# A change to a kernel

A Trainium2 kernel in raw Bass. Each change is traced through the code before it is run; then its result is given, and at the end why.

## The inputs

From the reference program:

~~~python
D_MODEL = 1024
BATCH = 1
SEQ = 512
DEPTH = 2
DEC_BATCH = 1
DEC_SEQ = 32
PAST_LEN = 512
CHUNK = 64
Q_BLOCK = 128
HEAD_DIM = 64
FOX_HEADS = 8
DIFF_HEADS = 4
RWKV_HEADS = 8
FOX_W = FOX_HEADS * HEAD_DIM
DIFF_W = DIFF_HEADS * 2 * HEAD_DIM
RWKV_W = RWKV_HEADS * HEAD_DIM
BRANCH_W = 512
N_BRANCH = 3
DECAY_LORA = 64
AAA_LORA = 64
GATE_LORA = 128
RWKV_IN = 3 * RWKV_W + DECAY_LORA + AAA_LORA + GATE_LORA
ROT_DIM = HEAD_DIM // 4
ROPE_THETA = 500000.0
N_MEM = 256
XATTN_HEADS = 4
XATTN_HEAD_DIM = 128
XATTN_W = XATTN_HEADS * XATTN_HEAD_DIM
FFN_HIDDEN = -(-8 * D_MODEL // (3 * 256)) * 256
IN_SPLITS = (FOX_W, FOX_W, FOX_W, FOX_HEADS, DIFF_W, DIFF_W, DIFF_W, RWKV_IN, N_BRANCH * D_MODEL)
IN_WIDTH = sum(IN_SPLITS)
RWKV_SPLITS = (RWKV_W, RWKV_W, RWKV_W, DECAY_LORA, AAA_LORA, GATE_LORA)
FORGET_BIAS_MEAN = 2.0
RMS_EPS = 1e-6
RWKV_GN_EPS = 64e-5
kernel_name = 'hybrid_fox_diff_rwkv7_stream_step'
~~~

The reference program's inputs, by name, type and shape:

~~~text
x_prompt: float32 [1, 512, 1024]
x_sample: float32 [1, 32, 1024]
mem_prompt: float32 [1, 256, 1024]
cache_fox_k: float32 [2, 1, 512, 8, 64]
cache_fox_v: float32 [2, 1, 512, 8, 64]
cache_fox_logf: float32 [2, 1, 512, 8]
cache_diff_k: float32 [2, 1, 512, 4, 2, 64]
cache_diff_v: float32 [2, 1, 512, 4, 128]
state_rwkv: float32 [2, 1, 8, 64, 64]
state_rwkv_shift: float32 [2, 1, 1792]
cache_mem_k: float32 [2, 1, 256, 4, 128]
cache_mem_v: float32 [2, 1, 256, 4, 128]
norm_mix_pre: float32 [2, 1024]
norm_mix_post: float32 [2, 1024]
w_in: float32 [2, 1024, 7944]
fox_forget_bias: float32 [2, 8]
diff_lambda: float32 [2, 4, 64]
diff_subln: float32 [2, 128]
rwkv_mu: float32 [2, 1792]
rwkv_w0: float32 [2, 512]
rwkv_w2: float32 [2, 64, 512]
rwkv_a0: float32 [2, 512]
rwkv_a2: float32 [2, 64, 512]
rwkv_g2: float32 [2, 128, 512]
rwkv_kk_scale: float32 [2, 512]
rwkv_ka: float32 [2, 512]
rwkv_rk: float32 [2, 8, 64]
rwkv_ln_gain: float32 [2, 512]
rwkv_ln_bias: float32 [2, 512]
w_branch: float32 [2, 3, 512, 1024]
w_out: float32 [2, 1024, 1024]
norm_x_pre: float32 [2, 1024]
norm_x_post: float32 [2, 1024]
norm_mem: float32 [2, 1024]
w_xq: float32 [2, 1024, 512]
w_xkv: float32 [2, 1024, 1024]
w_xo: float32 [2, 512, 1024]
norm_ffn_pre: float32 [2, 1024]
norm_ffn_post: float32 [2, 1024]
w_ffn_in: float32 [2, 1024, 5632]
w_ffn_out: float32 [2, 2816, 1024]
~~~

## The kernel

This version passes the check below. Parts that the changes do not touch are left out, as marked.

~~~python
from contextlib import ExitStack
import math
import numpy as np
import concourse.bass as bass
from concourse import mybir
F32 = mybir.dt.float32
BF16 = mybir.dt.bfloat16
F32R = mybir.dt.float32r
ACT = mybir.ActivationFunctionType
ALU = mybir.AluOpType
AX = mybir.AxisListType
ds = bass.ds
D_MODEL, SEQ, DEPTH, DEC_SEQ, PAST = 1024, 512, 2, 32, 512
CHUNK, HEAD_DIM, FOX_HEADS, DIFF_HEADS, RWKV_HEADS = 64, 64, 8, 4, 8
# ... lines 15 to 21 left out
HT = T // 2
KM = D_MODEL // P
TP = 9 * CHUNK
# ... lines 25 to 87 left out
def constants():
# ... lines 89 to 103 left out
    put("mdiff", np.where(k // CHUNK <= q // CHUNK, 0.0, -1e30))
# ... lines 105 to 109 left out
    put("reset", (np.arange(TP) % CHUNK != 0)[None, :])
# ... lines 111 to 122 left out
def build_program(nc, A, C_const, C_rope, O):
    (y_prompt, y_sample, p_fox_k, p_fox_v, p_fox_logf, p_diff_k, p_diff_v, p_state, p_shift, p_mem_k, p_mem_v,
     s_fox_k, s_fox_v, s_fox_logf, s_diff_k, s_diff_v, s_state, s_shift) = O
    proj_d = nc.dram_tensor("proj_scratch", (R_END, T), F32).ap()
    gate_d = nc.dram_tensor("gate_scratch", (3 * D_MODEL, T), F32).ap()
    dcum_d = nc.dram_tensor("dcum_scratch", (2, FOX_HEADS, T + PAST), F32).ap()
    with ExitStack() as ctx:
        def sb(name, shape, dt=F32):
            return ctx.enter_context(nc.sbuf_tensor(name, shape, dt))
        def twins(name, shape):
            at = -(-nc.sbuf_base // 32) * 32
            t = sb(name, shape)
            return t, nc.alloc_sbuf_tensor_at(name + "_r", shape, F32R, offset=at)
        def sem(name):
            return ctx.enter_context(nc.semaphore(name))
        xT = sb("xT", [P, KM, T])
        hT, hTR = twins("hT", [P, KM, T])
        ring = sb("ring", [P, RING, 8, P])
        WHI = sb("WHI", [P, 2, 8, P], F32R)
        WLO = sb("WLO", [P, 2, 8, P], F32R)
        brT, brTR = twins("brT", [P, 12, T])
        CB = sb("CB", [P, NCONST])
        identb = sb("identb", [P, P], BF16)
        mfoxb = sb("mfoxb", [P, P], BF16)
        mdiffb = sb("mdiffb", [P, P], BF16)
        ones = sb("ones", [P, P])
        VT = sb("VT", [P, P])
        small = sb("small", [P, 64])
        eps = sb("eps", [P, 4])
        lam4 = sb("lam4", [P, 4, HEAD_DIM])
        lamp = sb("lamp", [P, 2, HEAD_DIM])
        VR = sb("VR", [P, P])
        PLF = sb("PLF", [P, 4, 8])
        NU = 26000
        U, UR = twins("U", [P, NU])
        PS = ctx.enter_context(nc.psum_tensor("PS", [P, 8, 512], F32))
        def const(name):
            return CB[:, _c[name][0]:_c[name][1]]
        def vec(name, i):
            return VT[:, _v[name] + i:_v[name] + i + 1]
        def bank_on(b):
            return PS[:, b:min(b + 2, 8), :].rearrange("p a n -> p (a n)")
        def diff_scores(p, c):
# ... lines 166 to 171 stand in the diff
            at = [start]
            def carve(*dims, of=U):
                n = int(np.prod(dims))
                v = of[:, at[0]:at[0] + n]
                at[0] += n
                assert at[0] <= NU, at[0]
                if len(dims) == 1:
                    return v
                names = " ".join("abc"[:len(dims)])
                return v.rearrange(f"p ({names}) -> p {names}", **{"abc"[i]: d for i, d in enumerate(dims)})
            return carve
        cv = carver(0)
        SQ, RS = cv(KM, T), cv(T)
        xtok = cv(5, D_MODEL)
        FOX_BUF = 2 * T + 2 * (T + PAST) + 2 * T + 2 * (4 + 9 + 5) * HEAD_DIM
        cv = carver(FOX_BUF)
        EST = cv(4, T)
        AF = cv(T)
        DC = cv(T + PAST)
        LFT = cv(5, 8)
        LFX = cv(T + PAST)
        NDC = cv(T + PAST)
        TZ = cv(2, T)
        ONES = cv(SEQ)
        PAST_IN = FOX_BUF + 5 * T + 3 * (T + PAST) + 40 + 2 * T + SEQ
        HH = carver(NU - KM * T)(KM, T, of=UR)
        cv = carver(0)
        FQ, FK, FVR, FPK, FVT, FKT = ([], [], [], [], [], [])
        for _ in range(2):
            FQ.append(cv(2, T))
            FK.append(cv(2, T + PAST))
            FVR.append(cv(2, T))
            FPK.append(cv(2, 4, HEAD_DIM))
            FVT.append(cv(2, 9, HEAD_DIM))
            FKT.append(cv(2, 5, HEAD_DIM))
        cv = carver(max(PAST_IN, 2 * FOX_BUF))
        FP, FPT = cv(3, T), cv(6, 5 * P)
        FST = cv(3, 4)
        ESTL = carver(NU - KM * T - 4 * HT)(4, HT)
        cv = carver(0)
# ... lines 212 to 214 left out
        for h in range(2):
            if h == 1:
                cv = carver(FOX_BUF)
            DQ.append(cv(T))
            DK.append(cv(T + PAST))
            DVR.append(cv(T))
            DPK.append(cv(4, P))
            DVT.append(cv(9, P))
            DKT.append(cv(5, P))
# ... lines 224 to 231 left out
        LO = carver(3 * TP + 5 * TP + 9 * 4 * CHUNK + 36 * CHUNK * 2 + 18 * CHUNK)(12, T)
# ... lines 233 to 235 left out
        KR = cv(9, 2 * CHUNK)
        BE, KH = cv(9, CHUNK), cv(9, CHUNK)
        WGA = cv(3, 2, 3 * 2 * CHUNK)
        WG = [WGA[:, g].rearrange("p i (c n) -> p i c n", c=3) for g in range(3)]
        RTMP = WGA.rearrange("p g i n -> p (g i n)").rearrange("p (a n) -> p a n", a=4)
        NT = [cv(2, 3 * 2 * CHUNK).rearrange("p i (c n) -> p i c n", c=3) for _ in range(3)]
        MM = [cv(2, 3 * CHUNK).rearrange("p i (c n) -> p i c n", c=3) for _ in range(3)]
        PL = [[cv(3, CHUNK) for _ in range(12)] for _ in range(3)]
        DCOL = cv(9)
        XS = cv(2, CHUNK)
        ST = cv(12, CHUNK)
# ... lines 247 to 251 left out
        Yx = Kx
        cv = carver(KM * T + T)
        YT, YL = cv(KM, T), carver(KM * T + T)(KM, T, of=UR)
# ... lines 255 to 300 left out
        fx_scaled, fx_scores, fx_max, fx_exp, fx_norm, fx_turned, fx_put, fx_out, fx_evac = (
            sem("fx_" + n) for n in ("scaled", "scores", "max", "exp", "norm", "turned", "put", "out", "evac"))
# ... lines 303 to 305 left out
        (df_rot, df_rotated, df_scores, df_max, df_exp, df_comb, df_turned, df_put, df_out, df_sq, df_sum, df_rs,
         df_evac) = (sem("df_" + n) for n in ("rot", "rotated", "scores", "max", "exp", "comb", "turned", "put",
                                             "out", "sq", "sum", "rs", "evac"))
        lo_loaded, lo_mixed, lo_act, lo_done, lo_evac_act, lo_evac_dve, lo_stored = (
            sem("lo_" + n) for n in ("loaded", "mixed", "act", "done", "evac_act", "evac_dve", "stored"))
        (rw_loaded, rw_in, rw_sum, rw_clip, rw_exps, rw_chain, rw_state, rw_final, rw_fin, rw_stored) = (
            sem("rw_" + n) for n in ("loaded", "in", "sum", "clip", "exps", "chain", "state", "final", "fin",
                                     "stored"))
        rp_y, rp_mean, rp_yc, rp_sq, rp_var, rp_rs, rp_done = (
            sem("rp_" + n) for n in ("y", "mean", "yc", "sq", "var", "rs", "done"))
        rw_mm, rw_ev, rw_eva = ([sem(f"rw_{n}{g}") for g in range(3)] for n in ("mm", "ev", "eva"))
        xa_loaded, xa_stored, xa_scores, xa_max, xa_exp, xa_norm, xa_turned, xa_put, xa_out, xa_evac = (
            sem("xa_" + n) for n in ("loaded", "stored", "scores", "max", "exp", "norm", "turned", "put", "out",
                                     "evac"))
# ... lines 320 to 341 left out
        def _(sp):
# ... lines 343 to 351 left out
            for l in range(DEPTH):
# ... lines 353 to 368 left out
                def branch_loads():
# ... lines 370 to 436 left out
                    for p in range(RWKV_HEADS // 2):
# ... lines 438 to 442 left out
                        for h in range(2):
                            r = slice(64 * h, 64 * h + 64)
                            load(ST[r, 11, :],
# ... lines 446 to 448 left out
                        for i, t in enumerate((LWx, Ax)):
# ... lines 450 to 486 left out
                for v, j in enumerate(IN_ORDER):
# ... lines 488 to 506 left out
                for j in range(8):
                    k = 0
                    for part, kn in enumerate(FFO_SPLIT):
# ... lines 510 to 512 left out
            for b in range(5):
                sp.wait_ge(*((end_put, 5 + b // 2 + 1) if b % 2 == 0 else (end_put2, b // 2 + 1)))
                to = y_prompt[0, b * P:(b + 1) * P, 512:] if b < 4 else y_sample[0, :, 512:]
                sp.dma_start(to, otok[0:P if b < 4 else DEC_SEQ, b, 512:]).then_inc(far_half, 16)
            sp.wait_ge(far_half, 6 * 16)
        @block.tensor
        def _(pe):
# ... lines 520 to 584 left out
            def dense_split(l, g, q, v, rhs, first=True, last=True, it=0, per=0, per_v=None, need=None, exact=False,
# ... lines 586 to 590 left out
                for k in range(kn):
# ... lines 592 to 597 left out
                    terms = ((whi, xhi), (whi, xlo), (wlo, xhi)) + (((wlo, xlo),) if exact else ())
                    for n, (w, x) in enumerate(terms):
                        for h in range(2):
                            ins = mm(PS[:, 2 * q + h, 0:HT], w, half(x, h), start=(first and k == 0 and n == 0),
                                     stop=(last and k == kn - 1 and n == len(terms) - 1))
                ins.then_inc(tile_done if last else part_used, 1)
            def dense_first(l, g, v, rhs, need, sums=None):
# ... lines 605 to 607 left out
                for k0 in range(0, KM, step):
# ... lines 609 to 611 left out
                    for j in range(2):
                        for k in range(k0, k0 + step):
                            whi, wlo = (w[:, (v + j) % 2, k, :] for w in (WHI, WLO))
                            xhi, xlo = rhs(k)
                            for n, (w, x) in enumerate(((whi, xhi), (whi, xlo), (wlo, xhi))):
# ... lines 617 to 625 left out
            for l in range(DEPTH):
# ... lines 627 to 647 left out
                def late(s):
# ... lines 649 to 654 left out
                    for k in range(k0, k0 + 4):
                        xhi, xlo = of_h_split(k)
                        whi, wlo = (w[:, v % 2, k, :] for w in (WHI, WLO))
                        for i, (w, x) in enumerate(((whi, xhi), (whi, xlo), (wlo, xhi))):
# ... lines 659 to 665 left out
                for it in range(FOX_HEADS // 2):
# ... lines 667 to 723 left out
                    def fox_values(tiles):
# ... lines 725 to 728 left out
                        heads = [(h, slice(64 * h, 64 * h + 64), FPT[:, FOX_SLOT[k], :]) for h, k in enumerate(tiles)]
# ... lines 730 to 755 left out
                for it in range(DIFF_HEADS // 2):
                    g = l * 2 + it
                    for h in range(2):
# ... lines 759 to 762 left out
                        for i, src in enumerate((DQ[h], DK[h])):
# ... lines 764 to 796 left out
                        def scores(p):
# ... lines 798 to 800 left out
                            maps = [(c, slice(64 * c, 64 * c + 64), 2 * c if i == 4 else 2 * ((p + 1) % 2) + c) for c in range(2)]
# ... lines 802 to 860 left out
                def gate(q, h, k0=0, k1=8, it=0):
# ... lines 862 to 866 left out
                    for k in range(k0, k1):
                        xhi, xlo = of_h_split(k)
                        whi, wlo = (w[:, v % 2, k, :] for w in (WHI, WLO))
                        for i, (w, x) in enumerate(((whi, xhi), (whi, xlo), (wlo, xhi))):
# ... lines 871 to 882 left out
                for p in range(4):
                    c = slice(p * P, (p + 1) * P)
                    if p > 0:
                        pe.wait_ge(lo_evac_act, l * 12 + 3 * p - 1)
                    for s in range(2):
                        for i, r in enumerate((slice(0, 64), slice(64, 128))):
# ... lines 889 to 900 left out
                for it in range(RWKV_HEADS // 4):
                    for p in range(2):
# ... lines 903 to 917 left out
                        halves = (slice(0, 64), slice(64, 128))
                        eye = const("stack")[:, 0:64]
                        for r in halves:
                            ins = mm(PS[r, 5, 256:320], ST[r, 11, :], eye[r], start=True, stop=True)
                        ins.then_inc(rw_state, 1)
                        both(q0 + 2, it)
                        def three(gr, bank, at, step, pairs):
                            for c in range(3):
                                for n, (w, x) in enumerate(pairs):
                                    w_c, x_c = w(c), x(c)
                                    cols = slice(at + step * c, at + step * c + x_c.shape[-1])
                                    for r in (slice(0, 64), slice(64, 128)):
# ... lines 930 to 932 left out
                        def stage(s, gr):
                            X1, KA, HTt, X2, Ao, Vt, Kt, P4, Q8, M2, rt, Mst = (
                                (lambda c, a=a: a[:, c, :]) for a in PL[gr])
                            W, Y, WY, Bt, GB = (lambda c: WG[gr][:, 0, c, 0:64], lambda c: WG[gr][:, 0, c, 64:128],
                                                lambda c: WG[gr][:, 0, c, :], lambda c: WG[gr][:, 1, c, 0:64],
                                                lambda c: WG[gr][:, 1, c, :])
                            GTt = lambda c: WG[gr][:, 1, c, 64:128]
                            N2, Z, NZ, T2, Q4 = (lambda c: NT[gr][:, 0, c, 0:64], lambda c: NT[gr][:, 0, c, 64:128],
                                                 lambda c: NT[gr][:, 0, c, :], lambda c: NT[gr][:, 1, c, 0:64],
                                                 lambda c: NT[gr][:, 1, c, 64:128])
                            M, Mt = lambda c: MM[gr][:, 0, c, :], lambda c: MM[gr][:, 1, c, :]
                            ch = lambda c: 3 * gr + c
                            B, K, A, AR = (lambda c: BE[:, ch(c), :], lambda c: KH[:, ch(c), :],
                                           lambda c: KR[:, ch(c), 0:CHUNK], lambda c: KR[:, ch(c), :])
                            V = lambda c: Vx[:, CHUNK * ch(c):CHUNK * ch(c) + CHUNK]
                            st = lambda c: const("stack")[:, 0:64]
                            b0, b1 = 2 * gr, 2 * gr + 1
                            pe.wait_ge(rw_ev[gr], g * 12 + s)
                            if s > 1:
                                pe.wait_ge(rw_eva[gr], g * 11 + s - 1)
                            if s == 1:
                                three(gr, b0, 0, 128, [(B, AR)])
                                ins = three(gr, b1, 0, 128, [(K, AR)])
                            if s == 2:
                                three(gr, b0, 0, 64, [(A, B)])
                                three(gr, b0, 192, 64, [(V, st)])
                                three(gr, b1, 0, 64, [(A, st)])
                                ins = three(gr, b1, 192, 64, [(B, st)])
                            if s == 3:
                                three(gr, b0, 0, 64, [(KA, Vt)])
                                three(gr, b0, 192, 64, [(K, st)])
                                three(gr, b1, 0, 64, [(X2, X1)])
                                ins = three(gr, b1, 192, 64, [(X1, X2)])
                            if s == 4:
                                three(gr, b0, 0, 128, [(T2, NZ)])
                                ins = three(gr, b1, 0, 64, [(N2, T2)])
                            if s == 5:
                                three(gr, b0, 0, 64, [(Q4, Z)])
                                ins = three(gr, b1, 0, 64, [(P4, Q4)])
                            if s == 6:
                                ins = three(gr, b0, 0, 64, [(Q8, Z)])
                            if s == 7:
                                three(gr, b0, 0, 64, [(Ao, Z)])
                                three(gr, b0, 192, 64, [(Z, Ao)])
                                ins = three(gr, b1, 0, 128, [(Z, WY)])
                            if s == 8:
                                three(gr, b0, 0, 64, [(Mt, M)])
                                ins = three(gr, b1, 0, 128, [(M, WY)])
                            if s == 9:
# ... lines 982 to 996 stand in the diff
                                stage(s, gr)
                        for c in range(9):
                            gr, cc = divmod(c, 3)
                            if cc == 0:
# ... lines 1001 to 1007 stand in the diff
                                terms.append((PL[gr][11][:, cc, :], ST[:, c, :]))
                            for n, (w, x) in enumerate(terms):
                                if n == 2 and c < 8:
                                    pe.wait_ge(rw_chain, g * 10 + c + 1)
# ... lines 1012 to 1020 stand in the diff
                                ins = mm(PS[r, 0, CHUNK * i:CHUNK * i + CHUNK], ST[r, 9 + i, :], eye[r], start=True, stop=True)
                        ins.then_inc(rw_final, 1)
                        pe.wait_ge(rp_y, g + 1)
                        sums(Yx).then_inc(rp_mean, 1)
                        gate(q0 + 3, 0, 0, 4, it)
                        pe.wait_ge(rp_sq, g + 1)
                        sums(GN).then_inc(rp_var, 1)
                        gate(q0 + 3, 0, 4, 8, it)
                        gate(q0 + 3, 1, it=it)
                        if (it, p) == (1, 1):
                            both(22)
                            both(23)
                        pe.wait_ge(rw_fin, g + 1)
                        pe.wait_ge(rp_done, g + 1)
                pe.drain().then_inc(bar, 1)
                def of_branch(i):
                    return lambda k: (BH[:, 4 * i + k, :], brTR[:, 4 * i + k, :])
                for n in range(N_BR):
                    if n == 3:
                        pe.wait_ge(gt_evac, l * 48 + 50)
                    dense_split(l, G_BR + n, n % 4, V_BR + n, of_branch(n % 3), need=4 + 2 * n if n < 3 else None)
                for n in range(N_OUT):
                    dense_split(l, G_OUT + n, n % 3, V_OUT + n, lambda k: (YH[:, k, :], YL[:, k, :]), rot=3,
                                ready=(y_ready, l * KM) if n == 0 else None)
                    if n in (3, 5):
                        if n == 3:
                            pe.wait_ge(mem_step, l * 4 + 4)
                        else:
                            pe.wait_ge(mem_ready, l * KM + 4)
                        for a in range(4):
                            for t in range(2):
                                ins = tr(PS[:, 6 + a // 2, (a % 2 * 2 + t) * P:(a % 2 * 2 + t + 1) * P],
                                         mtok[:, t, (2 * (n - 3) + a) * P:(2 * (n - 3) + a + 1) * P], ident)
                        ins.then_inc(mem_turned, 1)
                pe.wait_ge(mem_ready, (l + 1) * KM)
                norm_added(l, 1)
                for s in range(4):
                    for u in range(2):
                        use_slot(l, U_MEM + 2 * s + u)
                    for t in range(2):
# ... lines 1061 to 1143 left out
                for n in range(N_FFO):
                    k0 = 0
                    for part, kn in enumerate(FFO_SPLIT):
# ... lines 1147 to 1162 left out
        def _(act):
            def f(out, in_, func, **kw):
                return act.activation(out, in_, func, **kw)
            def copy(out, in_):
                return act.copy(out, in_)
# ... lines 1168 to 1172 left out
            act.sem_inc(tile_freed_act, 4)
            act.sem_inc(gt_evac, 2)
            act.sem_inc(late_evac, 1)
            act.sem_inc(fx_put, 2)
# ... lines 1177 to 1183 left out
            def norm_rstd(l, k, to=RS):
# ... lines 1185 to 1193 left out
                f(to, RS, ACT.Exp, scale=-0.5)
# ... lines 1195 to 1203 left out
            for l in range(DEPTH):
# ... lines 1205 to 1212 left out
                for v, j in enumerate(IN_ORDER):
# ... lines 1214 to 1240 left out
                for it in range(FOX_HEADS // 2):
# ... lines 1242 to 1248 left out
                    def fox_prologue(h):
                        for to in (FVT, FKT):
                            b = next_job()
                            copy(to[it % 2][:, h, 0:4, :].rearrange("p a b -> p (a b)"), b[:, 0:256])
                            copy(to[it % 2][0:DEC_SEQ, h, 4, :], b[0:DEC_SEQ, 256:320])
# ... lines 1254 to 1351 left out
                for p in range(4):
                    for i in range(3):
                        j = 3 * p + i
                        act.wait_ge(lo_done, l * 12 + j + 1)
                        for s in range(2):
                            src, to = PS[:, 2 * (j % 3) + s, 0:HT], half(LO[:, 4 * i + p, :], s)
                            if i == 0:
                                f(to, src, ACT.Sigmoid, bias=vec("rwkv_w0", p))
                            elif i == 1:
                                f(to, src, ACT.Sigmoid, bias=vec("rwkv_a0", p))
                            else:
                                copy(to, src)
# ... lines 1364 to 1370 left out
                for it in range(RWKV_HEADS // 4):
                    for p in range(2):
# ... lines 1373 to 1376 left out
                        f(RTMP[:, 2, :], RTMP[:, 0, :], ACT.Exp)
                        f(RTMP[:, 3, :], RTMP[:, 0, :], ACT.Exp, scale=-1.0)
                        f(RTMP[:, 1, :], RTMP[:, 1, :], ACT.Exp)
                        gate_evac(q0, it)
                        gate_cast(q0 + 2, it)
                        act.wait_ge(rw_clip, g * 2 + 2)
                        f(KX, KX, ACT.Ln)
                        act.drain()
                        f(KX, KX, ACT.Exp, scale=-0.5, bias=eps[:, 2:3])
                        act.drain().then_inc(rw_exps, 1)
                        for n in (1, 2):
                            gate_evac(q0 + n, it)
                            gate_cast(q0 + n + 2, it)
                        def evac(s, gr):
                            def bank(i, at, k=1):
                                return PS[:, 2 * gr + i, at:at + 192 * k].rearrange("p (i c n) -> p i c n", i=k, c=3)
                            act.wait_ge(rw_mm[gr], g * 11 + s)
                            if s == 2:
                                copy(WG[gr][:, :, :, 0:64], bank(1, 0, 2))
                            if s == 3:
                                copy(WG[gr][:, 0:1, :, 64:128], bank(0, 0))
                                copy(PL[gr][6], bank(0, 192)[:, 0])
                            if s == 4:
                                copy(NT[gr][:, 1:2, :, 64:128], bank(1, 0))
                            if s == 5:
                                copy(PL[gr][8], bank(1, 0)[:, 0])
                            if s == 7:
                                copy(MM[gr], bank(0, 0, 2))
                            if s == 8:
                                copy(PL[gr][9], bank(0, 0)[:, 0])
                            act.drain().then_inc(rw_eva[gr], 1)
                        def skip(gr):
                            act.sem_inc(rw_eva[gr], 1)
                        for gr in range(3):
                            skip(gr)
                        for s in range(2, 9):
                            for gr in range(3):
                                if s == 6:
                                    skip(gr)
                                else:
                                    evac(s, gr)
# ... lines 1418 to 1423 stand in the diff
                        act.drain().then_inc(rw_fin, 1)
                        act.wait_ge(rp_yc, g + 1)
                        f(GN, Yx, ACT.Square).then_inc(rp_sq, 1)
                        act.wait_ge(rp_var, g + 1)
                        for s in range(2):
                            f(GN[:, s * (TP // 2):(s + 1) * (TP // 2)], PS[:, 2 + 2 * s, 0:TP // 2], ACT.Ln,
                              scale=1.0 / HEAD_DIM, bias=eps[:, 1:2])
                        act.drain()
                        f(GN, GN, ACT.Exp, scale=-0.5)
                        act.drain().then_inc(rp_rs, 1)
                        gate_evac(q0 + 3, it)
                        gate_cast(q0 + 5, it)
                sigmoids_and_tanhs()
                act.wait_ge(rp_done, l * 4 + 4)
                for q in (22, 23):
                    for h in range(2):
                        act.wait_ge(gt_done, l * 48 + 2 * q + h + 1)
                        f(half(GS[:, q - 22, :], h), PS[:, 6 + h, 0:HT], ACT.Sigmoid).then_inc(gt_evac, 1)
                    act.drain().then_inc(gs_ready, 1)
                    gate_cast(q + 2)
                phase_end(act, l, 1)
                act.sem_inc(tile_freed_act, N_BR)
                def sigmoid(n):
                    m = n % 4
                    act.wait_ge(gs_loaded[m], 16 * (l * (6 if m > 1 else 5) + n // 4 + (1 if m > 1 else 0)))
                    f(GS[:, n % 4, :], GS[:, n % 4, :], ACT.Sigmoid).then_inc(gs_ready, 1)
                for n in range(N_BR):
                    if n + 2 < N_BR:
                        sigmoid(n + 2)
                    v = V_BR + n + 2
                    c = unit_of(v)
                    tile(l, G_BR + n)
                    act.wait_ge(slot_loaded[c % RING], 16 * (l * USES[c % RING] + c // RING + 1))
                    copy(WHI[:, v % 2, 0:depth_of(v), :].rearrange("p k n -> p (k n)"),
                         ring[:, c % RING, 0:depth_of(v), :].rearrange("p k n -> p (k n)")).then_inc(gt_cast, 1)
                exps_and_logs()
                for n in range(N_OUT):
                    put_squared(l, 1, G_OUT, n)
                    if n == 0:
                        act.wait_ge(mem_loaded, 16 * (l + 1))
                        for t in range(2):
# ... lines 1465 to 1532 left out
        def _(dve):
            tt, ts, stt, copy = dve.tensor_tensor, dve.tensor_scalar, dve.scalar_tensor_tensor, dve.tensor_copy
# ... lines 1535 to 1538 left out
            dve.sem_inc(tile_freed_dve, 4)
            for s_ in (split_done, rw_free):
                dve.sem_inc(s_, 1)
            dve.sem_inc(gs_free, 4)
            dve.sem_inc(fx_evac, 2)
            dve.sem_inc(df_evac, 1)
# ... lines 1545 to 1605 left out
            for l in range(DEPTH):
# ... lines 1607 to 1614 left out
                for v, j in enumerate(IN_ORDER):
                    tile(l, G_IN + v)
                    split_unit(l, v + 2)
                    if j is None:
                        for h in range(2):
                            ts(half(TZ[0:8, 0, :], h), PS[0:8, 6 + h, 0:HT], small[0:8, 20:21], None, ALU.add)
                        dve.drain().then_inc(lf_step, 1)
                        dve.sem_inc(tile_freed_dve, 1)
# ... lines 1623 to 1653 left out
                    if v == FORGET_AT + 3:
# ... lines 1655 to 1660 left out
                        ts(NDC[0:8, :], DC[0:8, :], -1.0, None, ALU.mult)
# ... lines 1662 to 1665 left out
                for it in range(FOX_HEADS // 2):
# ... lines 1667 to 1673 left out
                    def fox_norm(k):
# ... lines 1675 to 1679 left out
                        ts(FP[0:m, k % 3, 0:n], FP[0:m, k % 3, 0:n], FST[0:m, k % 3, 2:3], None, ALU.mult) \
                            .then_inc(fx_norm, 1)
                    def fox_scale(h):
                        dve.wait_ge(fx_loaded[it % 2][h], (l * 2 + it // 2 + 1) * 16 * 7)
                        ts(FQ[it % 2][0:64, h, :], FQ[it % 2][0:64, h, :], HEAD_DIM ** -0.5, None, ALU.mult).then_inc(fx_scaled, 1)
# ... lines 1685 to 1707 left out
                for it in range(DIFF_HEADS // 2):
                    g = l * 2 + it
                    for h in range(2):
                        for i, x in enumerate((DQ[h], DK[h])):
# ... lines 1712 to 1719 left out
                            if i == 0:
                                ts(x, x, HEAD_DIM ** -0.5, None, ALU.mult)
                                dve.drain()
                            dve.sem_inc(df_rotated, 1)
# ... lines 1724 to 1747 left out
                        for k in range(6):
# ... lines 1749 to 1755 left out
                            if k >= 1:
# ... lines 1757 to 1763 left out
                                ts(DPB[0:m, q, 0, 0:n], DPB[0:m, q, 0, 0:n], st[:, 4:5], None, ALU.mult)
# ... lines 1765 to 1786 left out
                for p in range(4):
                    gate_split(2 + p)
                    dve.wait_ge(lo_evac_act, l * 12 + 3 * p + 1)
                    ts(LO[:, p, :], LO[:, p, :], -math.exp(-0.5), None, ALU.mult).then_inc(lo_evac_dve, 1)
# ... lines 1791 to 1804 left out
                for it in range(RWKV_HEADS // 4):
                    for p in range(2):
# ... lines 1807 to 1835 left out
                        ts(BEf, Kx, dvec("rwkv_kk_scale", 0), None, ALU.mult)
# ... lines 1837 to 1843 left out
                        ts(T1, Ax, -1.0, dvec("rwkv_ka", 0), ALU.add, ALU.mult)
# ... lines 1845 to 1847 left out
                        for s in range(2):
                            c = slice(s * (TP // 2), (s + 1) * (TP // 2))
                            ts(T0[:, c], PS[:, 2 + 2 * s, 0:TP // 2], 1e-24, 2.0 ** 20, ALU.max, ALU.mult)
# ... lines 1851 to 1854 left out
                        copy(DCOL, EL.rearrange("p (c n) -> p c n", c=9)[:, :, CHUNK - 1])
# ... lines 1856 to 1858 left out
                        tt(KR[:, :, CHUNK:], c9(Rx), c9(EL), ALU.mult)
                        dve.drain()
                        tt(KR[:, :, 0:CHUNK], BE, c9(EM), ALU.mult)
# ... lines 1862 to 1865 left out
                        for s in range(2):
                            c = slice(s * (TP // 2), (s + 1) * (TP // 2))
                            tt(BON[:, c], PS[:, 2 + 2 * s, 0:TP // 2], Vx[:, c], ALU.mult)
                        dve.wait_ge(rw_state, g * 10 + 1)
                        copy(ST[:, 8, :], PS[:, 5, 256:320]).then_inc(rw_chain, 1)
                        dve.drain()
                        for gr in range(3):
                            dve.sem_inc(rw_ev[gr], 1)
                        gate_rest(q0 + 3, it)
                        def evac(s, gr):
                            X1, KA, HTt, X2, Ao, Vt, Kt, P4, Q8, M2, rt, Mst = PL[gr]
                            wy, z = WG[gr][:, 0], NT[gr][:, 0, :, 64:128]
                            def v3(a):
                                return a.rearrange("p (c n) -> p c n", c=3)
                            def c3(name):
                                return v3(const(name))
                            def bank(i, at, n=64):
                                return v3(PS[:, 2 * gr + i, at:at + 3 * n])
                            dve.wait_ge(rw_mm[gr], g * 11 + s)
                            if s == 1:
                                b0, b1 = bank(0, 0, 128), bank(1, 0, 128)
                                tt(X1, b0[:, :, 0:64], c3("up_d"), ALU.mult)
                                tt(WG[gr][:, 1, :, 64:128], b0[:, :, 64:128], c3("up_i"), ALU.mult)
                                tt(KA, b1[:, :, 0:64], c3("up_s"), ALU.mult)
                                tt(HTt, b1[:, :, 64:128], c3("up_i"), ALU.mult)
                            if s == 2:
                                a = bank(0, 0)
                                tt(X2, a, c3("lo_d"), ALU.mult)
                                tt(Ao, a, c3("lo_o"), ALU.mult)
                                copy(Vt, bank(0, 192))
                            if s == 3:
                                copy(NT[gr][:, :, :, 0:64],
                                     PS[:, 2 * gr + 1, 0:384].rearrange("p (i c n) -> p i c n", i=2, c=3))
                                tt(z, X1, c3("stack"), ALU.add)
                            if s == 4:
                                copy(P4, bank(0, 0, 128)[:, :, 0:64])
                                tt(z, bank(0, 0, 128)[:, :, 64:128], z, ALU.add)
                            if s in (5, 6):
                                tt(z, bank(0, 0), z, ALU.add)
                            if s == 7:
                                copy(wy, bank(1, 0, 128))
                            if s == 8:
                                tt(wy, wy, bank(1, 0, 128), ALU.subtract)
                            if s == 9:
                                stt(wy, bank(1, 0, 128), -1.0, wy, ALU.mult, ALU.subtract)
                            if s == 10:
# ... lines 1912 to 1919 stand in the diff
                        for s in range(1, 10):
                            for gr in range(3):
                                evac(s, gr)
                        evac(10, 0)
                        for c in range(9):
                            dve.wait_ge(rw_state, g * 10 + c + 2)
                            to = c + 1 if c < 7 else c + 2
                            ts(ST[:, to, :], PS[:, 2 * (c // 3) + c % 3 % 2, 0:CHUNK], DCOL[:, c:c + 1], None, ALU.mult) \
                                .then_inc(rw_chain, 1)
                            if c < 2:
# ... lines 1930 to 1938 stand in the diff
                            stt(Yx[:, c], PS[:, 2 + 2 * s, 0:TP // 2], -1.0 / HEAD_DIM, Yx[:, c], ALU.mult, ALU.add)
                        dve.drain().then_inc(rp_yc, 1)
                        gate_rest(q0 + 4, it)
                        dve.wait_ge(rp_rs, g + 1)
                        stt(Yx, Yx, dvec("rwkv_ln_gain", 0), GN, ALU.mult, ALU.mult)
                        dve.drain()
                        stt(Yx, Yx, dvec("rwkv_ln_bias", 0), BON, ALU.add, ALU.add)
                        dve.drain()
                        dve.wait_ge(rw_gate_loaded, (g + 1) * 16)
                        tt(brT[:, ds(it * 2 + (8 + p), 1), :], mid(Yx[:, 0:T], T), mid(Gx[:, 0:T], T), ALU.mult)
                        dve.memset(BON[:, T:TP], 0.0)
                        dve.memset(Kx[:, T:TP], 0.0)
                        dve.drain().then_inc(rp_done, 1)
                gate_rest(23)
                split_x(brT[:, 0:4, :], BH[:, 0:4, :], brTR[:, 0:4, :], 4)
                gate_rest(24)
                split_x(brT[:, 4:8, :], BH[:, 4:8, :], brTR[:, 4:8, :], 4)
                gate_rest(25)
                phase_end(dve, l, 1)
                split_x(brT[:, 8:12, :], BH[:, 8:12, :], brTR[:, 8:12, :], 4)
                for n in range(N_BR):
                    i, to = n % 3, YT[:, n // 3:n // 3 + 1, :]
                    v = V_BR + n + 2
                    c = unit_of(v)
                    hi, lo, w = (x.rearrange("p k n -> p (k n)") for x in (
                        WHI[:, v % 2, 0:depth_of(v), :], WLO[:, v % 2, 0:depth_of(v), :], ring[:, c % RING, 0:depth_of(v), :]))
                    dve.wait_ge(gt_cast, l * CASTS + 19 + n + 1)
                    tt(lo, w, hi.bitcast(F32), ALU.subtract)
                    dve.drain().then_inc(split_done, 1)
                    dve.wait_ge(gs_ready, l * 24 + n + 1)
                    for h in range(2):
                        dst = to[:, :, h * HT:(h + 1) * HT] if i == 0 else mid(half(TM[:, n % 2, :], h), HT)
                        tt(dst, mid(PS[:, 2 * (n % 4) + h, 0:HT], HT), mid(half(GS[:, n % 4, :], h), HT), ALU.mult)
                    dve.drain().then_inc(tile_freed_dve, 1)
                    dve.sem_inc(gs_free, 1)
                    if i > 0:
                        tt(to, to, mid(TM[:, n % 2, :], T), ALU.add)
                        dve.drain()
                    if i == 2:
                        y_hi = YH[:, n // 3:n // 3 + 1, :]
                        take_high(y_hi, to)
                        dve.drain()
                        tt(YL[:, n // 3:n // 3 + 1, :], to, y_hi.bitcast(F32), ALU.subtract).then_inc(y_ready, 1)
                dve.sem_inc(tile_freed_dve, N_OUT + N_MEMKV)
                for n in range(N_OUT):
# ... lines 1984 to 1991 left out
                    if n == 2:
                        dve.wait_ge(mem_step, l * 4 + 3)
                        for t in range(2):
                            ts(mtok[:, t, :], mtok[:, t, :], small[:, 8 + t:9 + t], None, ALU.mult)
                        dve.drain().then_inc(mem_step, 1)
                    if n in (4, 6):
                        dve.wait_ge(mem_turned, l * 2 + n // 2 - 1)
                        for a in range(4):
                            ts(MNT[:, 2 * (n - 4) + a, :], PS[:, 6 + a // 2, a % 2 * 256:a % 2 * 256 + 256],
# ... lines 2001 to 2006 left out
                for n in range(N_XQ):
                    tile(l, G_XQ + n)
                    ts(half(QX[:, n, :], 1), PS[:, 2 * (n % 4) + 1, 0:HT], X_DIM ** -0.5, None, ALU.mult) \
# ... lines 2010 to 2014 left out
                for k in range(N_XT + 1):
# ... lines 2016 to 2019 left out
                    if k >= 1:
# ... lines 2021 to 2024 left out
                        ts(XP[:, j % 3, :], XP[:, j % 3, :], XST[:, j % 3, 2:3], None, ALU.mult) \
# ... lines 2026 to 2033 left out
                dve.sem_inc(tile_freed_dve, N_XO)
# ... lines 2035 to 2087 left out
                dve.sem_inc(tile_freed_dve, N_FFO)
# ... lines 2089 to 2102 left out
        def _(pool):
# ... lines 2104 to 2106 left out
            for s_ in (*fx_free, *fx_free, *df_free, xs_free, gt_free, gt_free):
                pool.sem_inc(s_, 1)
            pool.sem_inc(late_free, 4)
            pool.sem_inc(est_free, 4)
            for l in range(DEPTH):
# ... lines 2112 to 2131 left out
                def est_kept(e):
                    wait(est_stored[e % 4], 16 * (l * 3 + e // 4 + 1))
                    pool.sem_inc(est_free, 1)
                e = 0
                for v, j in enumerate(IN_ORDER):
# ... lines 2137 to 2155 left out
                def late_kept(q):
                    wait(late_stored[q % 4], 16 * (l * (N_LATE // 2) + q // 4 + 1))
                    pool.sem_inc(late_free, 1)
# ... lines 2159 to 2164 left out
                for it in range(FOX_HEADS // 2):
# ... lines 2166 to 2175 left out
                    for h in range(2):
                        wait(fx_evac, g * 2 + h + 3)
                        wait(fx_stored[h], (g + 1) * 64)
                        pool.sem_inc(fx_free[h], 1)
                for it in range(DIFF_HEADS // 2):
                    g = l * 2 + it
                    for h in range(2):
# ... lines 2183 to 2200 left out
                        pool.sem_inc(df_free[h], 1)
# ... lines 2202 to 2204 left out
                for src, to in ((SEQ - 1, p_shift), (T - 1, s_shift)):
                    dma(to[ds(l, 1)].rearrange("l b c -> (l b c)").rearrange("(c o) -> c o", o=1),
                        proj_d[R_RW:R_RW + RWKV_IN, src:src + 1], allow_slow_non_contiguous=True).then_inc(shift_stored, 16)
                def gate_kept(q, it=0):
                    wait(gt_stored[q % 2], 32 * (l * 11 + q // 2 + 1 + it * 4))
                    pool.sem_inc(gt_free, 1)
# ... lines 2211 to 2232 left out
                for it in range(RWKV_HEADS // 4):
                    for p in range(2):
# ... lines 2235 to 2239 left out
                        for h in range(2):
                            r = slice(64 * h, 64 * h + 64)
                            for i, o in enumerate((p_state, s_state)):
# ... lines 2243 to 2246 left out
                        pool.sem_inc(xs_free, 1)
# ... lines 2248 to 2261 left out
            for b in range(5):
                pool.wait_ge(end_put, b + 1)
                to = y_prompt[0, b * P:(b + 1) * P, 0:512] if b < 4 else y_sample[0, :, 0:512]
                dma(to, otok[0:P if b < 4 else DEC_SEQ, b, 0:512]).then_inc(end_stored, 16)
# ... lines 2266 to 2278 left out
def kernel(**inputs):
# ... lines 2280 to 2290 left out
    for name, a in zip(("const", "rope"), constants()):
        arrays[f"in_{name}_dram"] = a
        tables.append(nc.dram_tensor(f"in_{name}_dram", a.shape, _mybir.dt.from_np(a.dtype), kind="ExternalInput").ap())
    outs = [nc.dram_tensor(f"out_{i}_dram", shape, _mybir.dt.float32, kind="ExternalOutput").ap()
            for i, shape in enumerate(_OUTS)]
# ... lines 2296 to 2298 left out
~~~

## The check

Each version is built for the chip and then run in the instruction-level simulator with its race detector on. The run must end, and the outputs must be finite and agree with the reference within bounds. A version can fail by a data race, a semaphore race, a deadlock, NaN or inf, wrong values, a read of memory that it has not written, or a refusal by the build. The simulator fills memory that was never written with NaN and refuses most reads of bytes that still belong to an earlier tile.

## Change 1, to the kernel above

~~~diff
--- before.py
+++ after.py
@@ -166,6 +166,8 @@
             return pair(c) if DIFF_TILES[p] == 4 else PS[:, 2 * ((p + 1) % 2) + c, :]
         def x_bank(h):
             return 6 if h % 2 == 0 else 3
+        def out_bank(gr):
+            return (5, 2, 4)[gr]
         def pair(q):
             return PS[:, 2 * q:2 * q + 2, :].rearrange("p a n -> p (a n)")
         def carver(start=0):
@@ -982,15 +984,6 @@
                                 ins = three(gr, b1, 0, 128, [(M2, WY)])
                             if s == 10:
                                 ins = three(gr, b0, 0, 128, [(W, GB)])
-                            if s == 11:
-                                for c in range(3):
-                                    terms = [(Y(c), GTt(c)), (Vt(c), HTt(c))]
-                                    if ch(c) > 0:
-                                        terms.append((ST[:, ch(c), :], rt(c)))
-                                    for n, (w, x) in enumerate(terms):
-                                        for r in (slice(0, 64), slice(64, 128)):
-                                            ins = mm(PS[r, b1, 64 * c:64 * c + 64], w[r], x[r], start=(n == 0),
-                                                     stop=(n == len(terms) - 1))
                             ins.then_inc(rw_mm[gr], 1)
                         for s in range(1, 11):
                             for gr in range(3):
@@ -1001,7 +994,7 @@
                                 pe.wait_ge(rw_ev[gr], g * 12 + 11)
                             if c >= 1:
                                 pe.wait_ge(rw_chain, g * 10 + c)
-                            o = PS[:, 2 * gr + cc % 2, 0:CHUNK]
+                            o = PS[:, 1 + 2 * (c % 2), 0:CHUNK]
                             terms = [(WG[gr][:, 1, cc, 0:64], WG[gr][:, 0, cc, 64:128]),
                                      (PL[gr][6][:, cc, :], PL[gr][5][:, cc, :])]
                             if c >= 1:
@@ -1012,9 +1005,16 @@
                                 for r in halves:
                                     ins = mm(o[r], w[r], x[r], start=(n == 0), stop=(n == len(terms) - 1))
                             ins.then_inc(rw_state, 1)
+                            terms = [(WG[gr][:, 0, cc, 64:128], WG[gr][:, 1, cc, 64:128]),
+                                     (PL[gr][5][:, cc, :], PL[gr][2][:, cc, :])]
+                            if c >= 1:
+                                terms.append((ST[:, c, :], PL[gr][10][:, cc, :]))
+                            for n, (w, x) in enumerate(terms):
+                                for r in halves:
+                                    ins = mm(PS[r, out_bank(gr), 64 * cc:64 * cc + 64], w[r], x[r], start=(n == 0),
+                                             stop=(n == len(terms) - 1))
                             if cc == 2:
-                                pe.wait_ge(rw_chain, g * 10 + c + 1)
-                                stage(11, gr)
+                                ins.then_inc(rw_mm[gr], 1)
                         pe.wait_ge(rw_chain, g * 10 + 10)
                         for i in range(2):
                             for r in halves:
@@ -1418,6 +1418,11 @@
                         for gr in range(3):
                             for _ in range(3):
                                 skip(gr)
+                        for gr in range(3):
+                            act.wait_ge(rw_mm[gr], g * 11 + 11)
+                            copy(Yx[:, 192 * gr:192 * gr + 192], PS[:, out_bank(gr), 0:192])
+                            act.drain().then_inc(rw_ev[gr], 1)
+                        act.sem_inc(rp_y, 1)
                         act.wait_ge(rw_final, g + 1)
                         act.wait_ge(xs_free, g + 1)
                         copy(XS.rearrange("p a b -> p (a b)"), PS[:, 0, 0:2 * CHUNK])
@@ -1912,8 +1917,6 @@
                                 b0 = bank(0, 0, 128)
                                 tt(Mst, b0[:, :, 0:64], c3("stack"), ALU.add)
                                 tt(rt, b0[:, :, 64:128], KR[:, 3 * gr:3 * gr + 3, CHUNK:], ALU.add)
-                            if s == 11:
-                                copy(Yx[:, 192 * gr:192 * gr + 192], PS[:, 2 * gr + 1, 0:192])
                             dve.drain().then_inc(rw_ev[gr], 1)
                         if (it, p) == (0, 0):
                             dve.wait_ge(lo_stored, 16 * (l * 4 + 4))
@@ -1930,9 +1933,6 @@
                                 evac(10, c + 1)
                             if c == 1:
                                 dve.drain().then_inc(rw_free, 1)
-                            if c % 3 == 2:
-                                evac(11, c // 3)
-                        dve.sem_inc(rp_y, 1)
                         dve.wait_ge(rp_mean, g + 1)
                         for s in range(2):
                             c = slice(s * (TP // 2), (s + 1) * (TP // 2))
~~~

### Trace

1. The hunks, in order.
- A helper `out_bank(gr)` returns PSUM bank 5, 2 or 4.
- Stage 11 leaves the PE's `stage`. It wrote group outputs to bank `b1 = 2*gr + 1`.
- The chunk's state product `o` moves from `PS[:, 2 * gr + cc % 2, 0:CHUNK]` to `PS[:, 1 + 2 * (c % 2), 0:CHUNK]`.
- The output matmuls are issued per chunk into `PS[r, out_bank(gr), 64*cc : 64*cc+64]`. The third chunk of a group increments `rw_mm[gr]`, and the wait on `rw_chain` before stage 11 goes.
- ACT now copies three groups of 192 columns to `Yx`, increments `rw_ev[gr]`, then `rp_y`.
- DVE loses `if s == 11`, the calls `evac(11, c // 3)` and its `sem_inc(rp_y, 1)`.

2. Counts on `rw_mm[gr]`. Stages 1 to 10 give ten increments and the third chunk's output gives the eleventh. ACT waits for `g * 11 + 11`, and the next pass starts at `(g+1) * 11 + 1`. The totals agree.

3. Counts on `rw_ev[gr]`. Per pass DVE gives one from `dve.sem_inc(rw_ev[gr], 1)` and ten from `evac(1..10)`; ACT gives the twelfth. Can ACT's increment satisfy the PE's wait for `g * 12 + 11` too early? ACT waits for `rw_mm[gr]` at 11, which the PE reaches only after passing that wait. Can DVE's first increment of the next pass come before ACT's? DVE waits for `rp_mean`, which the PE gives after `pe.wait_ge(rp_y, g + 1)`, and ACT gives `rp_y` after all three copies and drains. Both questions close.

4. Is there a cycle? ACT reaches the new waits after its stage 8 and skips. The chain of chunks needs only PE and DVE: `rw_state`, `rw_chain` and `rw_ev[gr]` at 11. ACT's `rw_final` wait comes after its copies, and the PE gives `rw_final` without waiting for them. No cycle appears in the printed lines.

5. Operands of the moved output. The old terms were `(Y, GTt)`, `(Vt, HTt)` and `(ST[ch], rt)`. The new ones are `WG[gr][:, 0, cc, 64:128]` with `WG[gr][:, 1, cc, 64:128]`, `PL[5]` with `PL[2]`, and `ST[:, c, :]` with `PL[10]`. By the unpacking order, index 5 is `Vt`, 2 is `HTt` and 10 is `rt`, so they are the same operands. For c from 1 to 7, `ST[:, c, :]` is covered by the `n == 2` wait for `rw_chain` at `g * 10 + c + 1`. For c = 8, slot 8 is the early copy that brought `rw_chain` to `g * 10 + 1`. This closes.

6. First use of the output banks. Chunk 0 writes bank 5, which held group 2's stage 9 result. `evac(9, 2)` reads it on DVE before `evac(10, 0)`, and the PE waits for `rw_ev[0]` at 11, given by `evac(10, 0)` after a drain. Banks 2 and 4 held the stage 10 results of groups 1 and 2, and the PE waits for `rw_ev[1]` and `rw_ev[2]` at 11 before chunks 3 and 6. Against the stage readers the new banks are ordered.

7. The reader of the state product. The DVE line is
`ts(ST[:, to, :], PS[:, 2 * (c // 3) + c % 3 % 2, 0:CHUNK], DCOL[:, c:c + 1], ...)`.
Does the diff alter it? It lies between the hunk at 1912 to 1919 and the one at 1930. The offset after the first is +3 (1912 to 1917, less two lines), and the next hunk begins 1930 to 1933, again +3. The line is unchanged.

8. Banks by chunk.
- PE state writes, `1 + 2*(c%2)`: 1, 3, 1, 3, 1, 3, 1, 3, 1.
- DVE state reads: 0, 1, 0, 2, 3, 2, 4, 5, 4.
- PE output writes: 5, 5, 5, 2, 2, 2, 4, 4, 4.
At c = 0 DVE reads bank 0, columns 0:64, which holds group 0's stage 10 product, while the new state is in bank 1. The first state passed on is finite but wrong, so values would differ from the reference. Chunk by chunk, no read meets its own chunk's state product.

9. Are these mismatched reads at least ordered? After the seed copy `rw_chain` is `g*10 + 1`, and DVE's chunk c brings it to `g*10 + c + 2`.
- Chunk 0: DVE reads bank 0. The PE goes on to bank 5 (output) and bank 3 (chunk 1). No overlap.
- Chunk 1: the PE waits at n = 2 for `rw_chain` at `g*10 + 2`, finishes bank 3 and increments `rw_state` to `g*10 + 3`. DVE, after `evac(10, 1)`, waits for that value and reads bank 1, columns 0:64.
- Chunk 2 on the PE waits for `rw_chain` at `g*10 + c = g*10 + 2`, already met by DVE's chunk 0. It then writes `o` in bank 1, columns 0:64, with terms 0 and 1. Only term 2 waits for `g*10 + 3`, which DVE's chunk 1 read gives.
So the PE's write to bank 1 and DVE's read of the same bytes have no order between them. Would the chunk 1 output matmuls between them order it? They wait for nothing from DVE chunk 1. The suspicion stands.

10. The other places. At c = 3 DVE reads bank 2, columns 0:64, once `rw_state` arrives, and the PE at once writes chunk 3's output to bank 2, columns 0:64; nothing separates them. At c = 4 DVE reads bank 3 while chunk 5's first terms write bank 3 under a wait for `g*10 + 5`, which DVE's chunk 3 gives. At c = 6 the same happens in bank 4 with the output. The Trainium skill's page on PSUM says a TensorE write and a VectorE read of one bank and quadrant at once raise a collision, and the hardware does not arbitrate.

11. ACT's reads. Group 0's copy reads bank 5, which the PE leaves alone after chunk 2; groups 1 and 2 follow completed output groups. DVE's stray read of bank 5 at c = 7 has no printed order against ACT's read of bank 5. `Yx` is written by ACT before `rp_y`, and its later readers follow. Nothing here comes earlier than step 9.

12. Weighing. Two faults follow from one unchanged line: the stale states of step 8, seen only when outputs are compared, and the unordered bank 1 accesses of step 9, met in the first RWKV pass at chunks 1 and 2. The missing order holds on every schedule, and a race detector meets it during the run, before any comparison. The forecast is a data race in PSUM between the PE's chunk 2 state matmuls and DVE's chunk 1 read, with wrong values behind it.

Verdict before the run: it fails with a data race (chance of passing: 2 in 100).

### Result

The version failed with a data race.

~~~text
PsumBankConflict: PSUM bank conflict (core 0): DVE READ(PS) and the earlier PE WRITE(PS) both use PSUM bank 1, partitions 0-31, and nothing orders them: the earlier instruction is PE instruction #3553 and engine DVE is only synchronized with PE instructions through #3546.
Prior Instruction I-5376 :  PE Matmult wait:S[rw_chain]>=2 out=[dt.float32@PS_set+512:[[4096, 64], [1, 64]]] in=[dt.float32@U_set+7232:[[26000, 64], [1, 64]], dt.float32@U_set+7552:[[26000, 64], [1, 64]]] start_tensor_calc=True stop_tensor_calc=False tile_size=(64, 64) tile_position=(0, 0) 
Current Instruction I-30052 : DVE TensorScalarPtr wait:S[rw_state]>=3 out=[dt.float32@U_set+19849:[[26000, 128], [1, 64]]] in=[dt.float32@PS_set+512:[[4096, 128], [1, 64]], dt.float32@U_set+19585:[[26000, 128], [1, 1]]] op0=AluOpType.mult reverse0=False op1=AluOpType.bypass reverse1=False apply_transpose=False is_tensor_scalar_addr=False is_scalar_tensor_tensor=False is_tensor_tensor_scan=False negate_second_output=False  update:S[rw_chain]++1
  F
~~~

## Trying a fix

Step 9 found this: PE #3553, holding `rw_chain` >= 2, is chunk 2's first bank 1 matmul; DVE, holding `rw_state` >= 3, is chunk 1's read through the unmoved formula of step 7. The read must follow `o` to bank `1 + 2 * (c % 2)`, curing all nine chunks.

~~~diff
--- before.py
+++ after.py
@@ -1928,5 +1928,5 @@
                             dve.wait_ge(rw_state, g * 10 + c + 2)
                             to = c + 1 if c < 7 else c + 2
-                            ts(ST[:, to, :], PS[:, 2 * (c // 3) + c % 3 % 2, 0:CHUNK], DCOL[:, c:c + 1], None, ALU.mult) \
+                            ts(ST[:, to, :], PS[:, 1 + 2 * (c % 2), 0:CHUNK], DCOL[:, c:c + 1], None, ALU.mult) \
                                 .then_inc(rw_chain, 1)
                             if c < 2:
~~~

DVE then reads each chunk's own product. Chunk c + 2 reuses that bank only after `rw_chain` reaches `g * 10 + c + 2`, which DVE's chunk c gives. Output banks 5, 2 and 4 no longer meet a state read, and no count changes. What remains is a second fault around ACT's new writes to `Yx` or its shared increments of `rw_ev[gr]`, perhaps in left-out lines; the printed orders make that unlikely. Chance of passing: 90 in 100.

The patched version passed the check.

The pass confirms that reader and writer now agree on the bank and that the order holds, with values within the bounds; the patched version was not run on a chip. The patch cures the fault and adds no wait, and it gives up no part of the change. The second fault around `Yx` or `rw_ev[gr]` that the forecast allowed for did not show. No other printed reader needs mending.

## Why change 1 failed

The deciding rule, from the Trainium skill's PSUM page, is that TensorE and VectorE must not use one bank and quadrant at once. Before the change, `o` and the DVE read named the same banks, and chunk 2's `n == 2` wait on `rw_chain` already kept group 0's stage 11 off bank 1 until the chunk 1 read; the removed wait on `rw_chain` asked for the same value again. That wait stood after chunk 2's state matmuls, so keeping it would not have ordered the reported pair. A run on a chip could be harmed where the two accesses coincide: that page reports a collision error and mostly wrong data for colliding reads.

The trace in hindsight. The forecast of a data race was right. Step 9 decided it: "Only term 2 waits for `g*10 + 3`, which DVE's chunk 1 read gives."

The failing run settles the doubt at bank 1. It stopped before any values were compared, so the wrong values of step 8 were not shown, and the conflicts of step 10 and the stray bank 5 read of step 11 were not reached. In the patched version DVE's state reads use only banks 1 and 3, so those conflicts and the stray read are gone as well. Step 10 leaves out two places: at c = 5 and c = 8 DVE reads columns 0:64 of bank 2 or 4 with no order against that chunk's output, which goes to columns 128:192 of the same bank. The patch removes these too.

To carry over. When a producer's PSUM bank formula changes, find every reader of that product on other engines. Recompute both formulas for each trip, and check that the wait before a bank is reused can be met only after the read of that same bank.
